# A multi-block network of recurrent, attention and feed-forward layers over 256 tokens

A Trainium2 kernel in raw Bass, and a series of changes to it. Each change is traced through the code, then its result is given.

The build code records one list of instructions per engine in a `Queue`. A dependency is passed as a token, a pair of semaphore and value, on which the consuming queue waits, and `Queue.wait` leaves out a wait for a value that the queue has already seen. Weights stream in through `W`: the sync queue loads them into the `raw` ring, the scalar engine copies a rounded high part, and `low` writes the remainder, so that TensorE multiplies high and low parts into PSUM banks handed out by `psum`. Each `Turn` gives out the spot that has been free longest, and the tokens stored in `free` order its reuse. Side work such as the modulation, the gates and the gains is registered through `W.beside` next to the projections, and `X` holds the two 128-token halves until they are sent to `out`.

## The inputs

The reference program's inputs, by name, type and shape:

~~~text
x: float32 [1, 256, 1024]
p: float32 [1, 1, 256, 256]
w_in: float32 [1, 1024, 6736]
b_gate: float32 [1, 8]
conv_w: float32 [1, 4, 1024]
w_out: float32 [1, 1536, 1024]
norm_in: float32 [1, 1024]
m_norm: float32 [1, 1024]
rel_bias: float32 [32, 8]
w_ple: float32 [1, 256, 1024]
w_ple_gate: float32 [1, 1024, 1024]
norm_final: float32 [1024]
c_2: float32 [1, 1024]
positions_2: int32 [1, 256]
mod_w_2: float32 [2, 1024, 6144]
mod_b_2: float32 [2, 6144]
ln_g_2: float32 [2, 2, 1024]
ln_b_2: float32 [2, 2, 1024]
ffn_w_in_2: float32 [2, 1024, 5632]
ffn_conv_w_2: float32 [2, 3, 2816]
ffn_conv_b_2: float32 [2, 2816]
ffn_w_out_2: float32 [2, 2816, 1024]
mla_w_in_2: float32 [1, 1024, 576]
mla_q_norm_2: float32 [1, 256]
mla_w_uq_2: float32 [1, 256, 1536]
mla_kv_norm_2: float32 [1, 256]
mla_w_ukv_2: float32 [1, 256, 2048]
mla_w_o_2: float32 [1, 1024, 1024]
moba_w_in_2: float32 [1, 1024, 3072]
moba_w_o_2: float32 [1, 1024, 1024]
nsa_w_in_2: float32 [0, 1024, 2584]
nsa_cmp_pos_2: float32 [0, 2, 32, 128]
nsa_cmp_w1_2: float32 [0, 2, 4096, 128]
nsa_cmp_w2_2: float32 [0, 2, 128, 128]
nsa_w_o_2: float32 [0, 1024, 1024]
sb_w_in_2: float32 [0, 1024, 3072]
sb_w_o_2: float32 [0, 1024, 1024]
~~~

## The kernel

This version passes the check below. Parts that the changes do not touch are left out, as marked.

~~~python
import numpy as np
import concourse.bass as bass
from concourse import mybir
from contextlib import ExitStack
BIG = 1e30
COLS = [("norm_in", 8), ("conv_w", 32), ("fconv_w", 132), ("fconv_b", 44), ("q_norm", 2), ("kv_norm", 2),
        ("mod_b", 96), ("c", 8), ("b_gate", 2), ("inv_freq", 1), ("sign", 1), ("nf", 8), ("ln", 64)]
CONSTS = [("ident", 128), ("ones", 256), ("cm", 256), ("cmT", 256)]
def spans(table):
    out, at = {}, 0
    for name, n in table:
        out[name] = (at, at + n)
        at += n
    return out, at
COL_AT, NCOL = spans(COLS)
CONST_AT, NCONST = spans(CONSTS)
LAG = 1
DELAY = 2
P0, P1, P2, P3, P4, P5 = 0, .5, .25, 0, 0, .0
SHARE = 0.5
D1 = 1.05
D2 = 1.4
D3 = 2.0
D4 = 1.1
D5 = 0.6
R = [.85, .85, .85, .85, .85, .85, .85]
class Queue:
    def __init__(self, sem):
        self.sem, self.count, self.items, self.seen = sem, 0, [], {}
    def wait(self, tokens):
        for t in tokens:
            if t is None:
                continue
            if isinstance(t, list):
                self.wait(t)
                continue
            sem, value = t
            if self.seen.get(sem.name, 0) < value:
                self.seen[sem.name] = value
                self.items.append((None, (sem, value), None, None, 0))
    def op(self, tokens, fn, *args, **kw):
        self.wait(tokens)
        self.count += 1
        self.items.append((fn, args, kw, self.sem, 1))
        return self.sem, self.count
    def quiet(self, tokens, fn, *args, **kw):
        self.wait(tokens)
        self.items.append((fn, args, kw, None, 0))
    def dma(self, tokens, sem, value, fn, *args, **kw):
        self.wait(tokens)
        self.items.append((fn, args, kw, sem, 16))
        return sem, value
    def emit(self, eng):
        for fn, args, kw, sem, by in self.items:
            if fn is None:
                eng.wait_ge(*args)
            elif sem is None:
                fn(*args, **kw)
            else:
                fn(*args, **kw).then_inc(sem, by)
class Spot:
    clock = 0
    def __init__(self, ap):
        self.ap, self.free = ap, []
    @property
    def free(self):
        return self.tokens
    @free.setter
    def free(self, tokens):
        self.tokens = tokens
        Spot.clock += 1
        self.since = Spot.clock
class Turn:
    def __init__(self, aps):
        self.spots = [Spot(a) for a in aps]
    def add(self, ap, tokens):
        s = Spot(ap)
        s.free = tokens
        self.spots.insert(0, s)
        return s
    def get(self):
        s = min((x for x in self.spots if x.free is not None), key=lambda x: x.since)
        s.last, s.free = s.free, None
        return s
def build(nc, D, out):
    f32, f32r, i32 = mybir.dt.float32, mybir.dt.float32r, mybir.dt.int32
    ALU, ACT, AX = mybir.AluOpType, mybir.ActivationFunctionType, mybir.AxisListType
    MUL, ADD, SUB, MAX, MIN = ALU.mult, ALU.add, ALU.subtract, ALU.max, ALU.min
    ctx = ExitStack()
    with ctx:
        def sb(name, cols, dt=f32):
            return ctx.enter_context(nc.sbuf_tensor(name, [128, cols], dt))
        def sem(name):
            return ctx.enter_context(nc.semaphore(name))
        P, V, A, G, S = (Queue(sem(n)) for n in ("s_pe", "s_dve", "s_act", "s_pool", "s_sp"))
        ve, ac, po, pe = nc.vector, nc.scalar, nc.gpsimd, nc.tensor
        NR, NW = 5, 4
        ring_t = sb("ring", NR * 1024)
        raw = Turn([ring_t[:, i * 1024:(i + 1) * 1024] for i in range(NR)])
        for i, r_ in enumerate(raw.spots):
            r_.sem, r_.count = sem(f"s_w{i}"), 0
        def more_raw(ap, tokens):
            r_ = raw.add(ap, tokens)
            r_.sem, r_.count = sem(f"s_w{len(raw.spots) - 1}"), 0
        wsp = sb("wsp", NW * 2048, f32r)
        parts_ = Turn([wsp[:, i * 2048:(i + 1) * 2048] for i in range(NW)])
        def load(src, n=1024):
            s = raw.get()
            s.count += 16
            return s, S.dma(s.last, s.sem, s.count, nc.sync.dma_start, s.ap[:, 0:n], src)
        def rows(name, off, n):
            return load(bass.AP(D[name].tensor, off, [[0, 128], [1, n]]), n)
        class Stream:
            def __init__(self, plan):
                self.pool, self.turn, self.still = P0, 0.0, False
                self.plan, self.at, self.lows, self.ready, self.tasks, self.loads = plan, 0, 0, [], [], []
            def fetch(self):
                name, u, n = self.plan[len(self.ready) + len(self.loads)]
                self.loads.append(load(D[name][u][:, 0:n], n))
            def prepare(self):
                name, u, n = self.plan[len(self.ready)]
                if not self.loads:
                    self.fetch()
                r, tr = self.loads.pop(0)
                w = parts_.get()
                hi, lo = w.ap[:, 0:n], w.ap[:, 1024:1024 + n]
                th = A.op([tr, w.last], ac.copy, hi, r.ap[:, 0:n])
                self.ready.append([name, u, w, hi, lo, [th, tr], r, n])
            def low(self):
                name, u, w, hi, lo, toks, r, n = self.ready[self.lows]
                self.turn += self.pool
                if self.turn >= 1:
                    self.turn -= 1
                    tl = G.op(toks, po.tensor_tensor, lo, r.ap[:, 0:n], hi.bitcast(f32), SUB)
                else:
                    tl = V.op(toks, ve.tensor_tensor, lo, r.ap[:, 0:n], hi.bitcast(f32), SUB)
                r.free = [tl]
                toks[1] = tl
                self.lows += 1
            def next(self, name, u):
                while len(self.ready) < min(self.at + len(parts_.spots), len(self.plan)) and \
                        any(x.free is not None for x in parts_.spots):
                    self.prepare()
                    while len(self.ready) - self.lows > LAG:
                        self.low()
                while self.lows <= self.at:
                    self.low()
                got = self.ready[self.at]
                assert got[0:2] == [name, u], (got[0:2], name, u)
                self.at += 1
                return got[2:6]
            def done(self, w, last):
                w.free = [last]
                self.step(1.0)
# ... lines 155 to 163 left out
            def beside(self, gen, rate):
                t = [gen, rate, 0.0]
                self.tasks.append(t)
                return t
# ... lines 168 to 172 left out
        psum = Turn([ctx.enter_context(nc.psum_tensor(f"ps{i}", [128, 512], f32))[:, :] for i in range(8)])
        cst = sb("cst", NCONST)
        cols = sb("cols", NCOL)
        X = sb("X", 2048)[:, :].rearrange("p (t n) -> p t n", t=2)
# ... lines 177 to 180 left out
        AR_N, RA_N = 14864, 8192
# ... lines 182 to 187 left out
        gscr = nc.dram_tensor("gscr", [8, 128, 383], f32, kind="Internal").ap()
        def C(name, a=0, b=None):
            lo, hi = CONST_AT[name]
            return cst[:, lo + a:(hi if b is None else lo + b)]
        def K(name, i=0, n=1):
            lo = COL_AT[name][0]
            return cols[:, lo + i:lo + i + n]
        at = [0]
        def take(n):
            at[0] += n
            assert at[0] <= AR_N, at[0]
            return arena[:, at[0] - n:at[0]]
        sm_at = [0]
        def tiny(n):
            sm_at[0] += n
            assert sm_at[0] <= 512
            return small[:, sm_at[0] - n:sm_at[0]]
        def grid(ap, k):
            return ap.rearrange("p (k n) -> p k n", k=k)
        class Parts:
            def __init__(self, t, off, n):
                self.hi = [t[:, off + k * 256:off + (k + 1) * 256] for k in range(n)]
                self.lo = [t[:, off + (n + k) * 256:off + (n + k + 1) * 256] for k in range(n)]
                self.hi2 = [t[:, off + k * 256:off + (k + 2) * 256] for k in range(0, n, 2)]
                self.lo2 = [t[:, off + (n + k) * 256:off + (n + k + 2) * 256] for k in range(0, n, 2)]
                self.dep = [None] * n
            def part(self, a, b):
                p = Parts.__new__(Parts)
                p.hi, p.lo, p.dep = self.hi[a:b], self.lo[a:b], self.dep[a:b]
                return p
# ... lines 218 to 226 left out
        ID = C("ident")
        ones = C("ones")
        units = []
        def plan(name, n, cols_=1024):
            units.extend((name, u, cols_) for u in range(n))
# ... lines 232 to 262 left out
        W = Stream(units)
        for _ in range(3):
            W.fetch()
        t_cst2 = S.dma([], s_in[6], 16, nc.sync.dma_start, cst[:, 384:NCONST], D["consts"][:, 384:NCONST])
        def mm(tokens, o, l, r, start, stop, mark=False, group=True):
            if mark:
                return P.op(tokens, pe.matmul, o, l, r, start=start, stop=stop)
            P.quiet(tokens, pe.matmul, o, l, r, start=start, stop=stop)
# ... lines 271 to 275 left out
        def proj_b(x, nk, name, first, blocks, evac, outer=False):
            per = 8 // nk
            if outer:
                got = [W.next(name, first + j) for j in range(2)]
                b = psum.get()
                for k in range(nk):
                    c = slice(k * 128, (k + 1) * 128)
                    for m in range(2):
                        w, hi, lo, tw = got[m]
                        last = mm3([tw, x.dep[k], b.last], b.ap[:, m * 256:(m + 1) * 256], (hi[:, c], lo[:, c]),
                                   (x.hi[k], x.lo[k]), k == 0 and m == 0, k == nk - 1 and m == 1, k == nk - 1)
                b.free = evac(0, 2, b, last)
                for m in range(2):
                    W.done(got[m][0], last)
            w = None
            for j in range(2 if outer else 0, blocks):
                if j % per == 0:
                    w, hi, lo, tw = W.next(name, first + j // per)
                if j % 2 == 0:
                    b = psum.get()
                m = j % 2
                for k in range(nk):
                    c = slice(((j % per) * nk + k) * 128, ((j % per) * nk + k + 1) * 128)
                    last = mm3([tw, x.dep[k], b.last], b.ap[:, m * 256:(m + 1) * 256], (hi[:, c], lo[:, c]),
                               (x.hi[k], x.lo[k]), k == 0, k == nk - 1, k == nk - 1)
                if m == 1 or j == blocks - 1:
                    b.free = evac(j - m, m + 1, b, last)
                if j % per == per - 1 or j == blocks - 1:
                    W.done(w, last)
# ... lines 305 to 330 left out
        def split(f, hi, lo, tokens, pool=False):
# ... lines 332 to 336 left out
            return [t1, t2]
        def transposed(src, deps, dst, nk, scale=None, shift=None, need=None, order=None, apart=False):
            def dep(t, k):
                return deps[t][k // 4] if isinstance(deps[t], dict) else deps[t]
            pending = []
            def low_part():
                k, s, t1 = pending.pop(0)
                if k == 4:
                    t2 = G.op([t1], po.tensor_tensor, dst.lo2[k // 2], s.ap, dst.hi2[k // 2].bitcast(f32), SUB)
                else:
                    t2 = V.op([t1], ve.tensor_tensor, dst.lo2[k // 2], s.ap, dst.hi2[k // 2].bitcast(f32), SUB)
                s.free = [t2]
                dst.dep[k] = dst.dep[k + 1] = [t1, t2]
            banks = {}
            if apart:
                for k in range(0, nk, 2):
                    banks[k] = psum.get()
                    for i in range(2):
                        P.quiet([dep(0, k), banks[k].last, t_cst], pe.transpose,
                                banks[k].ap[:, i * 256:i * 256 + 128], src(0, k + i), ID)
            for k in order or range(0, nk, 2):
                b = banks[k] if apart else psum.get()
                for i in range(2):
                    for t in range(1 if apart else 0, 2):
                        o = b.ap[:, i * 256 + t * 128:i * 256 + (t + 1) * 128]
                        if i == 1 and t == 1:
                            last = P.op([dep(t, k), b.last, t_cst], pe.transpose, o, src(t, k + i), ID)
                        else:
                            P.quiet([dep(t, k), b.last, t_cst], pe.transpose, o, src(t, k + i), ID)
                if scale is None:
                    d = split(b.ap, dst.hi2[k // 2], dst.lo2[k // 2], [last])
                    b.free = d
                    dst.dep[k] = dst.dep[k + 1] = d
                elif shift is None:
                    t1 = [A.op([last, need], ac.activation, dst.hi[k + i], b.ap[:, i * 256:(i + 1) * 256],
                               ACT.Copy, scale=scale(k + i)) for i in range(2)]
                    for i in range(2):
                        t2 = V.op([t1, need], ve.scalar_tensor_tensor, dst.lo[k + i], b.ap[:, i * 256:(i + 1) * 256],
                                  scale(k + i), dst.hi[k + i].bitcast(f32), MUL, SUB)
                        dst.dep[k + i] = [t1, t2]
                    b.free = [t2]
                else:
                    s = wk.get()
                    for i in range(2):
                        o, f = s.ap[:, i * 256:(i + 1) * 256], b.ap[:, i * 256:(i + 1) * 256]
                        if k == 6:
                            t1 = A.op([last, s.last, need], ac.activation, o, f, ACT.Identity, bias=shift(k + i),
                                      scale=scale(k + i))
                        else:
                            t1 = V.op([last, s.last, need], ve.tensor_scalar, o, f, scale(k + i), shift(k + i),
                                      MUL, ADD)
                    b.free = [t1]
                    t1 = A.op([t1], ac.copy, dst.hi2[k // 2], s.ap)
                    pending.append((k, s, t1))
                    if len(pending) > 1:
                        low_part()
            while pending:
                low_part()
            if apart:
                W.still = False
        half_neg = tiny(8)
        t_hn = V.op([], ve.memset, half_neg, -0.5)
        def rsqrt(src, o, n, scale, eps, tokens):
            t = V.op(tokens, ve.tensor_scalar, o, src, scale, eps, MUL, ADD)
            return G.op([t, t_hn], po.tensor_tensor, o, o, half_neg[:, 0:n], ALU.pow)
        turn = [0]
        def copy(o, i, tokens):
            turn[0] += 1
            if turn[0] % 2:
                return V.op(tokens, ve.tensor_copy, o, i)
            return A.op(tokens, ac.copy, o, i)
        XT = Parts(XTr, 0, 8)
        qkT = grid(take(2048), 8)
        GTf = take(2048)
        GT = grid(GTf, 2)
        aqk = grid(take(2048), 8)
        azT = grid(take(1024), 4)
        iqT = grid(take(1024), 4)
        ikT = take(256)
        mv = take(2 * 4 * 258).rearrange("p (t h n) -> p t h n", t=2, h=4)
        avf = take(1024)
        av = grid(avf, 2)
        scr = take(2816)
        MX = Parts(ra, 0, 12)
        TB = grid(ra[:, 6144:8192], 8)
        sel, onehot = azT[0:4, 0:2, :].rearrange("p k n -> p (k n)"), av[0:32, 0, 0:384]
        ss = tiny(2)
        Y = GT
        dU = []
        for t in range(2):
            t1 = V.op([t_x[t]], ve.tensor_tensor, Y[:, t, :], X[:, t, :], X[:, t, :], MUL)
            t1 = V.op([t1], ve.tensor_reduce, ss[:, t:t + 1], Y[:, t, :], AX.X, ADD) if t == 1 else \
                A.op([t1], ac.activation, Y[:, t, :], Y[:, t, :], ACT.Copy, accum_out=ss[:, t:t + 1])
            t1 = rsqrt(ss[:, t:t + 1], ss[:, t:t + 1], 1, 1.0 / 1024, 1e-6, [t1])
            dU.append(V.op([t1], ve.tensor_scalar, Y[:, t, :], X[:, t, :], ss[:, t:t + 1], None, MUL))
        transposed(lambda t, k: Y[:, t, k * 128:(k + 1) * 128], dU, XT, 8, lambda k: K("norm_in", k), need=[t_cols],
                   apart=True)
        S.dma([], s_in[3], 16, nc.sync.dma_start, relb[0:32, :], D["rel_bias"])
        S.dma([], s_in[3], 32, nc.sync.dma_start, posi[:, 0:256],
              bass.AP(D["pos_r"].tensor, 0, [[0, 128], [1, 256]]))
        S.dma([], s_in[3], 48, nc.sync.dma_start, posi[:, 256:258], D["pos_c"])
        S.dma([], s_in[3], 64, nc.sync.dma_start, onehot, D["onehot"])
        S.dma([], s_in[3], 80, nc.sync.dma_start, sel, D["sel"])
        t_misc = S.dma([], s_in[3], 96, nc.sync.dma_start, pT, D["pT"].rearrange("(k p) n -> p k n", k=2))
        b = psum.get()
        last = mm([t_cst, t_cst2, t_misc, b.last], b.ap[0:8, 0:384], relb[0:32, :], onehot, True, True, True)
        grow = scr[0:8, 0:384]
        t = V.op([last], ve.tensor_copy, grow, b.ap[0:8, 0:384])
        b.free = [t]
        part = grow.ap[0][0]
        tg = G.dma([t], s_in[4], 16, nc.gpsimd.dma_start, gscr,
                   bass.AP(grow.tensor, grow.offset, [[part, 8], [0, 128], [1, 383]]))
        t_TB = G.dma([tg], s_rb, 16, nc.gpsimd.dma_start, TB.bitcast(f32),
                     bass.AP(gscr.tensor, 127, [[382, 128], [128 * 383, 8], [1, 256]]))
        cact = tiny(8)
        cc_ = K("c", 0, 8)
        ct = A.op([t_cols], ac.activation, cact, cc_, ACT.Tanh, scale=0.5)
        ct = V.op([ct], ve.scalar_tensor_tensor, cact, cact, 1.0, cc_, ADD, MUL)
        ct = V.op([ct], ve.tensor_scalar, cact, cact, 0.5, None, MUL)
        t_mod = {}
        MCi = [[tiny(32), tiny(16)], [tiny(32), tiny(16)]]
        r2_used = {}
        ones_r = sb("ones_r", 128, f32r)
        mr = sb("mr", 1024, f32r)
        t_or = A.op([t_cst], ac.copy, ones_r[:, :], ones[:, 0:128])
        def modulation():
            done, mr_free = [], []
            for i in range(2):
                mc, ab = MCi[i]
                for m in range(6):
                    pa = pp_ = None
                    for k in range(8):
# ... lines 469 to 476 left out
                        elif k == 1:
                            pp_ = A.op([tw, ct, done], ac.activation, acc[1], w.ap, ACT.Copy, scale=cact[:, k:k + 1])
                            w.free = [pp_]
                        else:
                            t1 = A.op([tw, ct], ac.activation, w.ap, w.ap, ACT.Copy, scale=cact[:, k:k + 1])
                            pp_ = G.op([t1, pp_], po.tensor_tensor, acc[1], acc[1], w.ap, ADD)
                            w.free = [pp_]
                        yield
                    t0 = G.op([pa, pp_], po.tensor_tensor, acc[0], acc[0], acc[1], ADD)
                    yield
                    row = m in (2, 5)
                    r = 0 if m == 2 else 1
                    while i and row and r not in r2_used:
                        yield
                    x = {0: 0, 1: 8, 3: 16, 4: 24}.get(m)
                    if row:
                        br, tb = rows("mod_b", i * 6144 + m * 1024, 1024)
                    for cb in range(2):
# ... lines 495 to 508 left out
                        else:
                            for k in range(4):
                                o = b.ap[:, 2 * k:2 * k + 2]
                                mm([t2, t_or, b.last], o, mr[:, k * 128:(k + 1) * 128], ones_r[:, 0:2], True, False)
                                last = mm([], o, mr[:, 512 + k * 128:640 + k * 128], ones_r[:, 0:2], False, True,
                                          k == 3)
                            y = x + cb * 4
# ... lines 516 to 523 left out
                    elif m in (1, 4):
# ... lines 525 to 527 left out
                        if n >= 0:
                            g_, b_ = K("ln", n * 16, 8), K("ln", n * 16 + 8, 8)
                            o_ = ab[:, 0:8] if m == 1 else ab[:, 8:16]
                            t = V.op([t], ve.tensor_tensor, o_, a_, b_, MUL)
# ... lines 532 to 537 left out
        mod = W.beside(modulation(), R[0])
        def until(key):
            while key not in t_mod:
                next(mod[0])
            return t_mod[key]
        d_b1 = {}
        def ev_iq(j, n, b, last):
            if j < 4:
                t = A.op([last], ac.activation, iqT[:, j:j + 2, :], grid(b.ap, 2), ACT.Copy)
                d_b1["iq", j] = d_b1["iq", j + 1] = t
            else:
                t = A.op([last], ac.activation, ikT, b.ap[:, 0:256], ACT.Copy)
                d_b1["ik"] = t
            return [t]
        proj_b(XT, 8, "w_iq", 0, 5, ev_iq, True)
        w, hi, lo, tw = W.next("w_g", 0)
        bw = psum.get()
        for k in range(8):
            c = slice(k * 96, (k + 1) * 96)
            last = mm3([tw, XT.dep[k], bw.last], bw.ap[0:96, 0:256], (hi[:, c], lo[:, c]), (XT.hi[k], XT.lo[k]),
                       k == 0, k == 7, k == 7)
        W.done(w, last)
        srow = scr[0:4, 1536:2816]
        ARr, FS, BC, MR, NM = (srow[:, i * 256:(i + 1) * 256] for i in range(5))
        iwT = wk.get()
        iw = tiny(16)
        t_fs = V.op([last, t_cols], ve.tensor_scalar, FS, bw.ap[32:36, 0:256], K("b_gate", 1)[0:4, :], None, ADD)
        t_iT = A.op([t_fs, iwT.last], ac.activation, iwT.ap[64:72, 0:256], bw.ap[64:72, 0:256], ACT.Copy,
                    scale=8.0 ** -0.5)
        t_li = V.op([t_iT], ve.tensor_scalar, ARr, bw.ap[0:4, 0:256], K("b_gate", 0)[0:4, :], None, ADD)
        bw.free = [t_li]
        t_nm, t_ar, t_bm = [], [], []
        def gates():
            t = V.op([t_fs], ve.scalar_tensor_tensor, BC, FS, -1.0, FS, MUL, MAX)
            yield
            t = A.op([t], ac.activation, BC, BC, ACT.Exp, scale=-1.0)
            yield
            t = V.op([t], ve.tensor_scalar, BC, BC, 1.0, None, ADD)
# ... lines 576 to 579 left out
            t = V.op([t, t2], ve.tensor_tensor, FS, FS, BC, SUB)
            t = V.op([t, t_cst], ve.tensor_tensor_scan, BC, ones[0:4, 0:256], FS, 0.0, MUL, ADD)
            yield
            t = V.op([t, t_li], ve.tensor_tensor, ARr, ARr, BC, SUB)
            t_ar.append(t)
            t = V.op([t], ve.tensor_tensor_scan, MR, ARr, ARr, 0.0, MAX, MAX)
            yield
            t_nm.append(V.op([t], ve.tensor_scalar, NM, MR, -1.0, None, MUL))
            t_bm.append(V.op(t_nm, ve.tensor_tensor, MR, MR, BC, ADD))
        gts = W.beside(gates(), D5)
        em, acol = tiny(8), tiny(8)
        def gate_columns():
            b = psum.get()
            for t in range(2):
                P.quiet([t_bm, b.last, t_cst], pe.transpose, b.ap[:, t * 4:t * 4 + 4],
# ... lines 595 to 672 left out
        def ev_mv(t, cb, b, last):
            t1 = copy(mv[:, t, 2 * cb:2 * cb + 2, 0:256], b.ap.rearrange("p (h n) -> p h n", h=2), [last])
            d_mv[t, 2 * cb] = d_mv[t, 2 * cb + 1] = t1
            return [t1]
# ... lines 677 to 683 left out
        def mlstm():
            t_em, t_ac = gate_columns()
            yield
            for h in range(4):
                ST = []
# ... lines 689 to 735 left out
        def ev_av(t, cb, b, last):
            d_av[t] = copy(av[:, t, :], b.ap, [last])
            return [d_av[t]]
# ... lines 739 to 749 left out
        nmx, smx = tiny(16), tiny(16)
        def attention(score, add_bias, value, dh, finish, may=lambda h: True, lag=3, ahead=None):
            items = [(h, t) for h in range(8) for t in range(2)]
            Ps, PTs, outs = {}, {}, {}
# ... lines 754 to 816 left out
        def score1(h, t, n, b):
            r = slice(64 * (h % 2), 64 * (h % 2) + 64)
            return mm([d_b1["aqk", h // 2], d_b1["aqk", 4 + h // 2], b.last], b.ap[:, 0:n],
                      aqk[r, h // 2, t * 128:(t + 1) * 128], aqk[r, 4 + h // 2, 0:n], True, True, True)
# ... lines 821 to 846 left out
        def ev_moz(t, cb, b, last):
            c, z = cb // 2, cb % 2
            g = GT[:, t, c * 512:(c + 1) * 512]
            if not z:
                d_g[t, c] = A.op([last, dXT], ac.activation, g, b.ap, ACT.Tanh, scale=0.5)
                return [d_g[t, c]]
            if t == 0:
                mns[c] = rows("m_norm", c * 512, 512)
            mn, tmn = mns[c]
            s = wk.get()
            t1 = A.op([last, s.last], ac.activation, s.ap, b.ap, ACT.Tanh, scale=0.5)
            t2 = V.op([t1], ve.scalar_tensor_tensor, s.ap, s.ap, 1.0, b.ap, ADD, MUL)
            t3 = V.op([t2, d_g[t, c]], ve.scalar_tensor_tensor, g, g, 1.0, s.ap, ADD, MUL)
            s.free = [t3]
            t4 = V.op([t3, tmn], ve.tensor_tensor, g, g, mn.ap[:, 0:512], MUL)
            if t == 1:
                mn.free = [t4]
            d_g[t, c] = t4
            return [t2]
        mns = {}
# ... lines 867 to 873 left out
                             GT[:, t, h * 256:(h + 1) * 256], MUL, MUL)
                d_hm[t] = d
        def gated_out(c):
            m = MX.part(4 * c, 4 * c + 4)
            m.hi2, m.lo2 = MX.hi2[2 * c:2 * c + 2], MX.lo2[2 * c:2 * c + 2]
            transposed(lambda t, k: hm[:, t * 4 + 2 * c + k // 2, (k % 2) * 128:(k % 2) * 128 + 128], d_hm, m, 4)
            MX.dep[4 * c:4 * c + 4] = m.dep
        d_hm = [None, None]
        gated(0)
        proj_a(XT, 8, "w_moz", 8, 2, lambda t, cb, b, l: ev_moz(t, 2 + cb, b, l),
               before=lambda cb, q: gated_out(0) if (cb, q) == (0, 1) else None)
        gated(1)
        d_r = [{}, {}]
        def ev_wo(t, cb, b, last):
            o = X[:, t, cb * 512:(cb + 1) * 512]
            d_r[t][cb] = V.op([last, dU], ve.tensor_tensor, o, o, b.ap, ADD)
            return [d_r[t][cb]]
        def before_out(cb, q):
            if q == 2:
                gated_out(1)
                W.finish(dsa)
            if q == 4:
                d = split(pT.rearrange("p k n -> p (k n)"), PT2.hi2[0], PT2.lo2[0], [t_misc, MX.dep[8:12]])
                PT2.dep = [d, d]
        PT2 = Parts(ra, 6144, 2)
        proj_a(MX, 12, "w_out", 0, 1, ev_wo, False, before_out)
        pl = {}
        PL = aqk.rearrange("p k n -> p (k n)").rearrange("p (t n) -> p t n", t=2)
        ple_end = []
        def ev_ple(t, cb, b, last):
            o = PL[:, t, cb * 512:(cb + 1) * 512]
# ... lines 905 to 908 left out
        proj_a(PT2, 2, "w_ple", 0, 2, ev_ple)
        cosT, sinT, posf = scr[:, 0:256], scr[:, 256:512], scr[:, 512:770]
        dist = grid(scr[:, 770:1282], 2)
        t_tab, t_dist = [], []
        def tables():
            t_pf = V.op([t_misc, MX.dep[8:12]], ve.tensor_copy, posf, posi[:, 0:258])
            a1 = wk.get()
            ang, kk_ = a1.ap[:, 0:256], a1.ap[:, 256:512]
            TWO_PI = 6.283185307179586
# ... lines 918 to 920 left out
            MAGIC = 12582912.0
# ... lines 922 to 953 left out
        def rms_start(t):
            t1 = V.op([d_x1[t]], ve.tensor_tensor, fs[:, 2 * t:2 * t + 1], fs[:, 2 * t:2 * t + 1],
                      fs[:, 2 * t + 1:2 * t + 2], ADD)
            d_x[t] = rsqrt(fs[:, 2 * t:2 * t + 1], fs[:, 2 * t:2 * t + 1], 1, 1.0 / 1024, 1e-6, [t1])
# ... lines 958 to 962 left out
        def ev_gate(t, cb, b, last):
# ... lines 964 to 973 left out
            d_x1[t][cb] = A.op([t3, fq.last], ac.activation, fq.ap, o, ACT.Square,
                               accum_out=fs[:, 2 * t + cb:2 * t + cb + 1])
            fq.free = [d_x1[t][cb]]
            if cb == 1:
# ... lines 978 to 980 left out
        W.finish(tbl)
        proj_a(XT, 8, "w_gate", 0, 2, ev_gate, True)
        rms_finish(1)
        more_raw(avf[:, 0:1024], [MX.dep[8:12]])
        parts_.add(ra[:, 6144:8192], [ple_end])
        W.pool = P3
        ALPHA = 4.0 ** 0.25
        st = tiny(24)
        mv2 = tiny(8)
        def modulated(i, which, deps):
            m = MCi[i][0]
            a, s_ = (8, 0) if which == 0 else (24, 16)
            transposed(lambda t, k: X[:, t, k * 128:(k + 1) * 128], deps, XT, 8,
                       lambda k: m[:, a + k:a + k + 1], lambda k: m[:, s_ + k:s_ + k + 1], [until((i, 1 if which == 0 else 4))], apart=True)
        d_g2 = [None, None]
        def gain(name, off, bias):
            dep = XT.dep
            for n in range(1 + bias):
                g, tg_ = rows(name, off + n * 1024, 1024)
                tg_ = A.op([tg_], ac.activation, g.ap, g.ap, ACT.Copy, scale=ALPHA)
                d_g2[0] = V.op([dep, d_g2[0], tg_], ve.tensor_tensor, X[:, 0, :], X[:, 0, :], g.ap, ADD if n else MUL)
                d_g2[1] = G.op([dep, d_g2[1], tg_], po.tensor_tensor, X[:, 1, :], X[:, 1, :], g.ap, ADD if n else MUL)
                g.free = [d_g2[0], d_g2[1]]
                yield
                yield
        d_z = [None, None]
        later = []
        def resid(r, i, t, cb, b, last):
            W.finish(gn)
            cs = slice(cb * 512, (cb + 1) * 512)
            s = wk.get()
            t1 = V.op([last, until((i, 5 if r else 2)), s.last], ve.tensor_tensor, s.ap, b.ap, R2[:, r, cs], MUL)
            if t == 1 and cb == 1:
                ln_finish(0)
            if i == 0 and t == 1 and cb == 1:
                r2_used[r] = [t1]
            x = X[:, t, cs]
            if cb == 0 and r == 0:
                t2 = V.op([t1, d_g2[t]], ve.tensor_tensor, x, x, s.ap, ADD)
                s.free = [t2]
                V.op([t2], ve.bn_stats, st[:, 2 * t * 6:2 * t * 6 + 6], x)
            elif cb == 0:
                t2 = G.op([t1, d_g2[t]], po.tensor_tensor, x, x, s.ap, ADD)
                later.append((s, t2))
            else:
                t2 = V.op([t1, d_g2[t]], ve.tensor_tensor, x, x, s.ap, ADD)
                s.free = [t2]
                t3 = V.op([t2], ve.bn_stats, st[:, (2 * t + 1) * 6:(2 * t + 1) * 6 + 6], x)
                t2 = t3
                if r:
                    s, t2 = later.pop(0)
                    s.free = [t2]
                    t2 = V.op([t2, t3], ve.bn_stats, st[:, 2 * t * 6:2 * t * 6 + 6], X[:, t, 0:512])
                m = mv2[:, t * 4:t * 4 + 4]
                t1_ = V.op([t2], ve.bn_aggr, m[:, 0:2], st[:, t * 12:(t + 1) * 12].rearrange("p (c s) -> p c s", c=2))
                d_z[t] = rsqrt(m[:, 1:2], m[:, 2:3], 1, 1.0, 1e-5, [t1_])
            return [t1]
        normed = {}
        def ln_finish(t):
            m = mv2[:, t * 4:t * 4 + 4]
            t2 = V.op([d_z[t]], ve.tensor_scalar, m[:, 3:4], m[:, 0:1], m[:, 2:3], -1.0, MUL, MUL)
            t3 = V.op([t2], ve.tensor_scalar, X[:, t, 0:512], X[:, t, 0:512], m[:, 2:3], m[:, 3:4], MUL, ADD)
            t4 = A.op([t2], ac.activation, X[:, t, 512:1024], X[:, t, 512:1024], ACT.Identity, bias=m[:, 3:4],
                      scale=m[:, 2:3])
            normed[t] = {0: t3, 1: t4}
        def layer_norm():
            ln_finish(1)
            return [normed[0], normed[1]]
        gp = Turn([ra[:, q * 1024:(q + 1) * 1024] for q in range(3)])
        def ffn(i):
            outs = [[psum.get() for _ in range(2)] for _ in range(2)]
            held = []
            def second(u, last_one):
                g, dg = held.pop(0)
                W.still = last_one
                if last_one:
                    got = [W.next(f"ffn_o{i}", 2 * u + e) for e in range(2)]
                for t, e in ((0, 0), (0, 1), (1, 0), (1, 1)) if last_one else ((0, 0), (1, 0), (0, 1), (1, 1)):
                    if last_one:
                        w, hi, lo, tw = got[e]
                    elif t == 0:
                        w, hi, lo, tw = W.next(f"ffn_o{i}", 2 * u + e)
                    k0 = u == 0 and e == 0
                    k1 = last_one and e == 1
                    if True:
                        c = slice(e * 256 + t * 128, e * 256 + (t + 1) * 128)
                        cl = slice(512 + e * 256 + t * 128, 512 + e * 256 + (t + 1) * 128)
                        for cb in range(2):
                            cs = slice(cb * 512, (cb + 1) * 512)
                            last = mm3([tw, dg, outs[t][cb].last], outs[t][cb].ap, (g.ap[:, c], g.ap[:, cl]),
                                       (hi[:, cs], lo[:, cs]), k0, k1, k1 or (t == 1 and cb == 1))
                            if k1:
                                outs[t][cb].free = resid(1, i, t, cb, outs[t][cb], last)
                    if t == 1 and not last_one:
                        W.done(w, last)
                if last_one:
                    W.done(got[0][0], last)
                    W.done(got[1][0], last)
                g.free = [last]
            for u in range(11):
                hold = {}
                def eva(j, n, b, last):
                    s = wk.get()
                    t1s = [A.op([last, s.last, t_cols], ac.activation, s.ap[:, q * 256:(q + 1) * 256],
                                b.ap[:, q * 256:(q + 1) * 256], ACT.Identity, bias=K("fconv_b", i * 22 + 2 * u + q),
                                scale=K("fconv_w", i * 66 + 44 + 2 * u + q)) for q in range(2)]
                    fr = []
                    for q in range(2):
                        hb = b.ap[:, q * 256:(q + 1) * 256]
                        o = s.ap[:, q * 256:(q + 1) * 256]
                        t1 = t1s
                        for j2 in (1, 0):
                            sh = 2 - j2
                            t1 = V.op([t1], ve.scalar_tensor_tensor, o[:, sh:256], hb[:, 0:256 - sh],
                                      K("fconv_w", i * 66 + 22 * j2 + 2 * u + q), o[:, sh:256], MUL, ADD)
                        fr.append(t1)
                    hold["a"] = s, A.op(fr, ac.activation, s.ap, s.ap, ACT.Gelu_apprx_tanh)
                    return fr
                def evb(j, n, b, last):
                    s, t1 = hold["a"]
                    g = gp.get()
                    t2 = V.op([last, t1], ve.tensor_tensor, s.ap, s.ap, b.ap, MUL)
                    d = split(s.ap, g.ap[:, 0:512], g.ap[:, 512:1024], [t2, g.last], pool=True)
                    s.free = [d[1]]
                    held.append((g, d))
                    return [t2]
                proj_b(XT, 8, f"ffn_a{i}", 2 * u, 2, eva, u == 0)
                proj_b(XT, 8, f"ffn_b{i}", 2 * u, 2, evb)
                if u:
                    second(u - 1, False)
            second(10, True)
        modulated(0, 0, d_x)
        gn = W.beside(gain("norm_final", 0, False), 0.7)
# ... lines 1114 to 1119 left out
        CT, OT = Parts(ra, 0, 4), Parts(ra, 2048, 8)
# ... lines 1121 to 1145 left out
        def ev_kr(j, n, b, last):
            t2, t3 = rope(kr, b, last)
            d_kr.append(t3)
            return [t2]
# ... lines 1150 to 1153 left out
        def ev_k(j, n, b, last):
            t1 = copy(kT[:, j:j + 2, :], grid(b.ap, 2), [last])
            d_k[j] = d_k[j + 1] = t1
            return [t1]
        def ev_v(t, cb, b, last):
            d_v[t, cb] = copy(vv[:, t, cb * 512:(cb + 1) * 512], b.ap, [last])
            return [d_v[t, cb]]
# ... lines 1161 to 1177 left out
        def bias2(h, t, n, b, p, toks_):
            return V.op(toks_, ve.scalar_tensor_tensor, p, b.ap[:, 0:n], 192.0 ** -0.5, C("cm", 256 - n, 256),
                        MUL, ADD)
        def fin2(k, b, last):
            OT.dep[k] = split(b.ap[:, 0:256], OT.hi[k], OT.lo[k], [last, extra_end])
            return OT.dep[k]
        def val2(j, h):
            return d_v[j, h // 4], vv[:, j, h * 128:(h + 1) * 128]
# ... lines 1186 to 1193 left out
            def before(cb, q):
                while cb == 0 and (OT.dep[2 * q] is None or OT.dep[2 * q + 1] is None):
                    next(task[0])
                    W.step(SHARE)
# ... lines 1198 to 1204 left out
        W.pool = P4
        gn = W.beside(gain("ln", 0, True), 0.7)
        more_raw(cqf, [mla_end])
        more_raw(qrf, [mla_end])
        extra = parts_.add(ra[:, 4096:6144], [mla_end])
        ffn(0)
        parts_.spots.remove(extra)
        d2 = layer_norm()
        mod[1] = R[5]
        modulated(1, 0, d2)
        W.pool = P5
        gn = W.beside(gain("ln", 2048, True), 0.7)
        def ev_q3(j, n, b, last):
            t1 = A.op([last], ac.activation, qT[:, j:j + 2, :], grid(b.ap, 2), ACT.Copy, scale=128.0 ** -0.5)
            d_q[j] = d_q[j + 1] = t1
            return [t1]
        def score3(h, t, n, b):
            return mm([d_q[h], d_k[h], b.last], b.ap[:, 0:n], qT[:, h, t * 128:(t + 1) * 128], kT[:, h, 0:n],
                      True, True, True)
        def bias3(h, t, n, b, p, toks_):
            return V.op([toks_, t_dist], ve.scalar_tensor_tensor, p, dist[:, t, 0:n], -(2.0 ** -(h + 1)),
                        b.ap[:, 0:n], MUL, ADD)
        proj_a(XT, 8, "moba_v", 0, 2, ev_v)
        extra_end.append(extra.free)
        moba = W.beside(attention(score3, bias3, val2, 128, fin2, lambda h: d_k[h] is not None), D4)
        d_k[0:8] = [None] * 8
        OT.dep[0:8] = [None] * 8
        for h in range(0, 8, 2):
            proj_b(XT, 8, "moba_q", h, 2, lambda j, n, b, l: ev_q3(h + j, n, b, l))
            proj_b(XT, 8, "moba_k", h, 2, lambda j, n, b, l: ev_k(h + j, n, b, l))
        proj_a(OT, 8, "moba_o", 0, 2, lambda t, cb, b, l: resid(0, 1, t, cb, b, l), True,
               with_heads(moba))
        d1 = layer_norm()
        mod[1] = R[6]
        modulated(1, 1, d1)
        gn = W.beside(gain("ln", 4096, True), 0.7)
        parts_.add(ra[:, 4096:6144], [(P.sem, P.count)])
        ffn(1)
        d2 = layer_norm()
        g, tg_ = rows("ln", 6144, 1024)
        bb, tb_ = rows("ln", 7168, 1024)
        s_out = sem("s_out")
        for t in range(2):
            t1 = V.op([*d2[t].values(), tg_], ve.tensor_tensor, X[:, t, :], X[:, t, :], g.ap, MUL)
            t1 = V.op([t1, tb_], ve.tensor_tensor, X[:, t, :], X[:, t, :], bb.ap, ADD)
            S.dma([t1], s_out, 16 * (t + 1), nc.sync.dma_start, out[t * 128:(t + 1) * 128, :], X[:, t, :])
        S.wait([(s_out, 32)])
        block = ctx.enter_context(nc.Block())
        @block.sync
        def _(eng):
            S.emit(eng)
        @block.gpsimd
        def _(eng):
            G.emit(eng)
        @block.scalar
        def _(eng):
            A.emit(eng)
        @block.vector
        def _(eng):
            V.emit(eng)
        @block.tensor
        def _(eng):
            P.emit(eng)
def constants():
    c = np.zeros((128, NCONST), np.float32)
    def put(name, a):
        c[:a.shape[0], CONST_AT[name][0]:CONST_AT[name][0] + a.shape[1]] = a
# ... lines 1272 to 1295 left out
def pack_a(w):
    nk, ncb = w.shape[0] // 128, w.shape[1] // 512
    return w.reshape(nk // 2, 2, 128, ncb, 512).transpose(3, 0, 2, 1, 4).reshape(ncb * nk // 2, 128, 1024)
def layout(I):
# ... lines 1300 to 1309 left out
    def put(name, m):
        c[:m.shape[0], COL_AT[name][0]:COL_AT[name][0] + m.shape[1]] = m
    def col(v):
        return v.reshape(-1, 128).T
# ... lines 1314 to 1323 left out
    put("inv_freq", np.tile(inv, 4)[:, None])
    put("nf", col(a["norm_final"]))
    put("ln", col(np.stack([a["ln_g_2"], a["ln_b_2"]], 2).reshape(-1)))
    put("sign", np.tile(np.repeat(np.array([-1.0, 1.0], f), 32), 2)[:, None])
# ... lines 1328 to 1373 left out
def kernel(**inputs):
# ... lines 1375 to 1378 left out
    D = {k[3:]: nc.dram_tensor(k, v.shape, mybir.dt.from_np(v.dtype), kind="ExternalInput").ap()
         for k, v in arrays.items()}
    out = nc.dram_tensor("out_0", (256, 1024), mybir.dt.float32, kind="ExternalOutput").ap()
# ... lines 1382 to 1385 left out
~~~

## The check

Each version is built for the chip and then run in the instruction-level simulator with its race detector on. The run must end, and the outputs must be finite and agree with the reference within bounds. A version can fail by a data race (a PSUM bank conflict among them), a semaphore race, a deadlock, NaN or inf, wrong values, a read of memory that it has not written, or a refusal by the build. The simulator fills memory that was never written with NaN and refuses most reads of bytes that still belong to an earlier tile.

## Change 1, to the kernel above

~~~diff
--- before.py
+++ after.py
@@ -424,11 +424,11 @@
         Y = GT
         dU = []
         for t in range(2):
-            t1 = V.op([t_x[t]], ve.tensor_tensor, Y[:, t, :], X[:, t, :], X[:, t, :], MUL)
-            t1 = V.op([t1], ve.tensor_reduce, ss[:, t:t + 1], Y[:, t, :], AX.X, ADD) if t == 1 else \
-                A.op([t1], ac.activation, Y[:, t, :], Y[:, t, :], ACT.Copy, accum_out=ss[:, t:t + 1])
+            t1 = A.op([t_x[t]], ac.activation, Y[:, t, :], X[:, t, :], ACT.Square, accum_out=ss[:, t:t + 1])
             t1 = rsqrt(ss[:, t:t + 1], ss[:, t:t + 1], 1, 1.0 / 1024, 1e-6, [t1])
-            dU.append(V.op([t1], ve.tensor_scalar, Y[:, t, :], X[:, t, :], ss[:, t:t + 1], None, MUL))
+            t2 = V.op([t1], ve.tensor_scalar, Y[:, t, 0:512], X[:, t, 0:512], ss[:, t:t + 1], None, MUL)
+            t3 = A.op([t1], ac.activation, Y[:, t, 512:1024], X[:, t, 512:1024], ACT.Copy, scale=ss[:, t:t + 1])
+            dU.append({0: t2, 1: t3})
         transposed(lambda t, k: Y[:, t, k * 128:(k + 1) * 128], dU, XT, 8, lambda k: K("norm_in", k), need=[t_cols],
                    apart=True)
         S.dma([], s_in[3], 16, nc.sync.dma_start, relb[0:32, :], D["rel_bias"])
@@ -438,16 +438,6 @@
         S.dma([], s_in[3], 64, nc.sync.dma_start, onehot, D["onehot"])
         S.dma([], s_in[3], 80, nc.sync.dma_start, sel, D["sel"])
         t_misc = S.dma([], s_in[3], 96, nc.sync.dma_start, pT, D["pT"].rearrange("(k p) n -> p k n", k=2))
-        b = psum.get()
-        last = mm([t_cst, t_cst2, t_misc, b.last], b.ap[0:8, 0:384], relb[0:32, :], onehot, True, True, True)
-        grow = scr[0:8, 0:384]
-        t = V.op([last], ve.tensor_copy, grow, b.ap[0:8, 0:384])
-        b.free = [t]
-        part = grow.ap[0][0]
-        tg = G.dma([t], s_in[4], 16, nc.gpsimd.dma_start, gscr,
-                   bass.AP(grow.tensor, grow.offset, [[part, 8], [0, 128], [1, 383]]))
-        t_TB = G.dma([tg], s_rb, 16, nc.gpsimd.dma_start, TB.bitcast(f32),
-                     bass.AP(gscr.tensor, 127, [[382, 128], [128 * 383, 8], [1, 256]]))
         cact = tiny(8)
         cc_ = K("c", 0, 8)
         ct = A.op([t_cols], ac.activation, cact, cc_, ACT.Tanh, scale=0.5)
@@ -550,6 +540,16 @@
                 d_b1["ik"] = t
             return [t]
         proj_b(XT, 8, "w_iq", 0, 5, ev_iq, True)
+        b = psum.get()
+        last = mm([t_cst, t_cst2, t_misc, b.last], b.ap[0:8, 0:384], relb[0:32, :], onehot, True, True, True)
+        grow = scr[0:8, 0:384]
+        t = V.op([last], ve.tensor_copy, grow, b.ap[0:8, 0:384])
+        b.free = [t]
+        part = grow.ap[0][0]
+        tg = G.dma([t], s_in[4], 16, nc.gpsimd.dma_start, gscr,
+                   bass.AP(grow.tensor, grow.offset, [[part, 8], [0, 128], [1, 383]]))
+        t_TB = G.dma([tg], s_rb, 16, nc.gpsimd.dma_start, TB.bitcast(f32),
+                     bass.AP(gscr.tensor, 127, [[382, 128], [128 * 383, 8], [1, 256]]))
         w, hi, lo, tw = W.next("w_g", 0)
         bw = psum.get()
         for k in range(8):
@@ -886,7 +886,7 @@
         d_r = [{}, {}]
         def ev_wo(t, cb, b, last):
             o = X[:, t, cb * 512:(cb + 1) * 512]
-            d_r[t][cb] = V.op([last, dU], ve.tensor_tensor, o, o, b.ap, ADD)
+            d_r[t][cb] = V.op([last], ve.tensor_tensor, o, o, b.ap, ADD)
             return [d_r[t][cb]]
         def before_out(cb, q):
             if q == 2:
@@ -1012,6 +1012,8 @@
             t1 = V.op([last, until((i, 5 if r else 2)), s.last], ve.tensor_tensor, s.ap, b.ap, R2[:, r, cs], MUL)
             if t == 1 and cb == 1:
                 ln_finish(0)
+                if final:
+                    final_gain(G, po, 0, 512, 1024)
             if i == 0 and t == 1 and cb == 1:
                 r2_used[r] = [t1]
             x = X[:, t, cs]
@@ -1034,13 +1036,25 @@
                 m = mv2[:, t * 4:t * 4 + 4]
                 t1_ = V.op([t2], ve.bn_aggr, m[:, 0:2], st[:, t * 12:(t + 1) * 12].rearrange("p (c s) -> p c s", c=2))
                 d_z[t] = rsqrt(m[:, 1:2], m[:, 2:3], 1, 1.0, 1e-5, [t1_])
+                if t and final:
+                    final_gain(V, ve, 0, 0, 512)
             return [t1]
         normed = {}
-        def ln_finish(t):
+        final = []
+        s_out = sem("s_out")
+        sent = []
+        def final_gain(q, eng, t, c0, c1):
+            (g, tg_), (bb, tb_) = final
+            x = X[:, t, c0:c1]
+            t1 = q.op([normed[t][0], normed[t][1], tg_], eng.tensor_tensor, x, x, g.ap[:, c0:c1], MUL)
+            t1 = q.op([t1, tb_], eng.tensor_tensor, x, x, bb.ap[:, c0:c1], ADD)
+            sent.append(S.dma([t1], s_out, 16 * len(sent) + 16, nc.sync.dma_start,
+                              out[t * 128:(t + 1) * 128, c0:c1], x))
+        def ln_finish(t, cut=512):
             m = mv2[:, t * 4:t * 4 + 4]
             t2 = V.op([d_z[t]], ve.tensor_scalar, m[:, 3:4], m[:, 0:1], m[:, 2:3], -1.0, MUL, MUL)
-            t3 = V.op([t2], ve.tensor_scalar, X[:, t, 0:512], X[:, t, 0:512], m[:, 2:3], m[:, 3:4], MUL, ADD)
-            t4 = A.op([t2], ac.activation, X[:, t, 512:1024], X[:, t, 512:1024], ACT.Identity, bias=m[:, 3:4],
+            t3 = V.op([t2], ve.tensor_scalar, X[:, t, 0:cut], X[:, t, 0:cut], m[:, 2:3], m[:, 3:4], MUL, ADD)
+            t4 = A.op([t2], ac.activation, X[:, t, cut:1024], X[:, t, cut:1024], ACT.Identity, bias=m[:, 3:4],
                       scale=m[:, 2:3])
             normed[t] = {0: t3, 1: t4}
         def layer_norm():
@@ -1079,6 +1093,8 @@
                 g.free = [last]
             for u in range(11):
                 hold = {}
+                if i and u == 8:
+                    final.extend([rows("ln", 6144, 1024), rows("ln", 7168, 1024)])
                 def eva(j, n, b, last):
                     s = wk.get()
                     t1s = [A.op([last, s.last, t_cols], ac.activation, s.ap[:, q * 256:(q + 1) * 256],
@@ -1240,15 +1256,10 @@
         gn = W.beside(gain("ln", 4096, True), 0.7)
         parts_.add(ra[:, 4096:6144], [(P.sem, P.count)])
         ffn(1)
-        d2 = layer_norm()
-        g, tg_ = rows("ln", 6144, 1024)
-        bb, tb_ = rows("ln", 7168, 1024)
-        s_out = sem("s_out")
-        for t in range(2):
-            t1 = V.op([*d2[t].values(), tg_], ve.tensor_tensor, X[:, t, :], X[:, t, :], g.ap, MUL)
-            t1 = V.op([t1, tb_], ve.tensor_tensor, X[:, t, :], X[:, t, :], bb.ap, ADD)
-            S.dma([t1], s_out, 16 * (t + 1), nc.sync.dma_start, out[t * 128:(t + 1) * 128, :], X[:, t, :])
-        S.wait([(s_out, 32)])
+        ln_finish(1, 704)
+        final_gain(G, po, 1, 704, 1024)
+        final_gain(V, ve, 1, 0, 704)
+        S.wait(sent[-1:])
         block = ctx.enter_context(nc.Block())
         @block.sync
         def _(eng):
~~~

The change shares the first normalisation with the scalar engine, moves the `TB` computation after the `w_iq` projection, drops the `dU` wait in `ev_wo`, and sends the output in four slices through `final_gain`. Two things are to be checked: whether `ev_wo` writes `X` only after all `dU` readers of `X` have finished, and whether `S.wait(sent[-1:])` covers all four transfers on `s_out`.

For each `t`, `dU` holds `t2` (vector, columns 0:512) and `t3` (scalar, columns 512:1024), the tokens of the two readers of `X`. The `ACT.Square` read comes before both through `rsqrt`. In `transposed`, `deps[t][k // 4]` makes k 0 to 3 wait on key 0 and k 4 to 7 on key 1. The loop over `banks` covers t = 0 and the main loop t = 1, so the PE queue passes waits on all four tokens. The `w_out` matmul behind `last` comes later in that queue, and the Trainium skill's TensorE page states that matmuls start and complete in program order. `last` thus implies that the four readers have finished.

`final` is filled at `u == 8` of `ffn(1)`, and `resid` then reaches t = 1, cb = 1 once, which gives two calls of `final_gain`; two more follow `ffn(1)`. `16 * len(sent) + 16` yields 16, 32, 48 and 64, and each transfer adds 16. The sum is 64 only when all four have landed, and `sent[-1:]` waits for 64. The slices 512:1024, 0:512, 704:1024 and 0:704 fill both halves of `out`.

Verdict: it passes the check.

Result: the version passed the check.

## Change 2, on top of change 1

~~~diff
--- before.py
+++ after.py
@@ -1259,7 +1259,7 @@
         ln_finish(1, 704)
         final_gain(G, po, 1, 704, 1024)
         final_gain(V, ve, 1, 0, 704)
-        S.wait(sent[-1:])
+        S.wait(sent)
         block = ctx.enter_context(nc.Block())
         @block.sync
         def _(eng):
~~~

The change makes the closing wait on the sync queue take every token in `sent` rather than only the last one. Two things are to be checked: whether waiting on the intermediate values of `s_out` is sound while several output transfers increment it, and whether the final value waited for implies that every slice of `out` has landed.

`final_gain` is called four times, and `16 * len(sent) + 16` gives its tokens on `s_out` the values 16, 32, 48 and 64. Each transfer waits only for its own `t1`, a vector or Pool token, and not for the transfer before it. `S.wait(sent)` runs through `Queue.wait`, which appends an item for every value above `seen`, so the sync queue ends with waits for 16, 32, 48 and 64.

When the wait for 16 is reached, all four transfers have been issued and can be in flight together. The Trainium skill's DMA page says that completion is not FIFO per issuing engine, and that transfers in flight on one semaphore fill each other's count. The 16 meant for the first slice can come from the first transfer or from the last, so this wait has more than one possible source: a semaphore race.

The value 64 is four times 16 and is reached only when every slice has landed. Since the four waits stand together and the last is sound, a chip would not be harmed; the rule broken is the detector's.

Verdict: it fails with a semaphore race.

Result: the version failed with a semaphore race.

~~~text
SemaphoreRace: SP (I-818) waits for semaphore $121 s_out >= 16, which can be met by SP (I-809) (incremented it to 16) and also by SP (I-815) (incremented it to 64): on hardware the wait may pass after either.
~~~

## Change 3, on top of change 1

~~~diff
--- before.py
+++ after.py
@@ -438,6 +438,16 @@
         S.dma([], s_in[3], 64, nc.sync.dma_start, onehot, D["onehot"])
         S.dma([], s_in[3], 80, nc.sync.dma_start, sel, D["sel"])
         t_misc = S.dma([], s_in[3], 96, nc.sync.dma_start, pT, D["pT"].rearrange("(k p) n -> p k n", k=2))
+        b = psum.get()
+        last = mm([t_cst, t_cst2, t_misc, b.last], b.ap[0:8, 0:384], relb[0:32, :], onehot, True, True, True)
+        grow = scr[0:8, 0:384]
+        t = V.op([last], ve.tensor_copy, grow, b.ap[0:8, 0:384])
+        b.free = [t]
+        part = grow.ap[0][0]
+        tg = G.dma([t], s_in[4], 16, nc.gpsimd.dma_start, gscr,
+                   bass.AP(grow.tensor, grow.offset, [[part, 8], [0, 128], [1, 383]]))
+        t_TB = G.dma([tg], s_rb, 16, nc.gpsimd.dma_start, TB.bitcast(f32),
+                     bass.AP(gscr.tensor, 127, [[382, 128], [128 * 383, 8], [1, 256]]))
         cact = tiny(8)
         cc_ = K("c", 0, 8)
         ct = A.op([t_cols], ac.activation, cact, cc_, ACT.Tanh, scale=0.5)
@@ -1012,8 +1022,6 @@
             t1 = V.op([last, until((i, 5 if r else 2)), s.last], ve.tensor_tensor, s.ap, b.ap, R2[:, r, cs], MUL)
             if t == 1 and cb == 1:
                 ln_finish(0)
-                if final:
-                    final_gain(G, po, 0, 512, 1024)
             if i == 0 and t == 1 and cb == 1:
                 r2_used[r] = [t1]
             x = X[:, t, cs]
~~~

The change adds a copy of the `grow`, `gscr` and `TB` block before `cact`, keeping the one after the `w_iq` projection, and removes the `final_gain` call on `G` from `resid`. Two things are to be checked: whether each token on `s_in[4]` and `s_rb` stands for the transfer that it follows, and whether the remaining `final_gain` calls write all of `out`.

The early block and the kept one both use (`s_in[4]`, 16) and (`s_rb`, 16). The early transfers reach 16 on each semaphore, so the later tokens do not stand for the later transfers, and `G.seen` drops the second wait on `tg`. For `out`, the calls left send 0:512 of rows 0 to 127, then 704:1024 and 0:704 of rows 128 to 255; columns 512 to 1023 of the first half are never sent. Both places are faulty, but a third is met earlier.

`grow` is the same `scr[0:8, 0:384]` twice. The early `tg` transfer reads it, each of 8 rows 128 times, and signals its end on `s_in[4]`. The later `V.op([last], ve.tensor_copy, grow, ...)` waits only for its matmul, whose tokens are `[t_cst, t_cst2, t_misc, b.last]`; `tg` is handed to the Pool queue's `TB` load. The vector write to `grow` is thus unordered against that read: a data race.

The later transfers wait for this copy, and `out` is compared only after the run, so the race comes first. The same operands give `grow` equal values, so this write alone would not harm a chip.

Verdict: it fails with a data race.

Result: the version failed with a data race.

~~~text
RaceCondition: Single-core race (core 0)
WRITE(arena) without proper synchronization with prior op READ(arena) that updates s_in4 to 16, but this WRITE only waited on s_in4 >= 0. The prior op is SDMA packets on SWDGE queue 0 (qPoolDynamic) engines 0,1,2,3,4,5,6,7 (#0 on engine 0).
Prior Instruction I-822 :  PL DMACopy wait:S[s_dve]>=14 out=[dt.float32@gscr_set:[[383, 1024], [1, 1], [1, 383]]] in=[dt.float32@arena_set+12048:[[14864, 8], [0, 128], [1, 383]]] queue=qPoolDynamic mode=Copy oob_is_err=True cce_op=AluOpType.bypass single_packet=False ant_dge_precooked=False  update:S[s_in4]+=16
Current Instruction I-2819 : DVE TensorCopy wait:S[s_pe]>=11 out=[dt.float32@arena_set+12048:[[14864, 8], [1, 384]]] in=[dt.float32@ps0_set:[[512, 8], [1, 384]]]  update:S[s_dve]++1
Prior Instruction Traceback:
  File
~~~
